# A change to a kernel

A Trainium2 kernel in Tile. Each change is traced through the code before it is run; then its result is given, and at the end why.

## The inputs

From the reference program:

~~~python
D_MODEL = 1024
BATCH = 1
SEQ = 1024
DEPTH = 1
DEC_BATCH = 8
DEC_SEQ = 1
PAST_LEN = 4096
PAGE_SIZE = 128
N_HEADS = 8
HEAD_DIM = 64
D_ATT = N_HEADS * HEAD_DIM
N_IDX_HEADS = 8
IDX_DIM = 64
TOPK_MAX = 256
D_RNN = D_MODEL - D_ATT
N_RNN_BLOCKS = 8
RNN_BLOCK = D_RNN // N_RNN_BLOCKS
CONV_W = 4
LRU_C = 8.0
N_BUCKETS = 32
MAX_DISTANCE = 128
D_FF = 4 * D_MODEL
DN_ALPHA = (2 * DEPTH) ** 0.25
DN_BETA = (8 * DEPTH) ** -0.25
LN_EPS = 1e-5
Q_BLOCK = 128
IN_SIZES = (D_ATT, D_ATT, D_ATT, N_IDX_HEADS * IDX_DIM, IDX_DIM, N_IDX_HEADS, D_RNN, D_RNN)
D_IN = sum(IN_SIZES)
kernel_name = "hymba_dsa_rglru_decoder_step"
_first_inputs = setup_inputs
_narrow_inputs = setup_inputs
~~~

The reference program's inputs, by name, type and shape:

~~~text
x_prompt: float32 [1, 1024, 1024]
x_sample: float32 [8, 1, 1024]
cache_k: float32 [1, 320, 128, 8, 64]
cache_v: float32 [1, 320, 128, 8, 64]
cache_k_idx: float32 [1, 320, 128, 64]
state_h: float32 [1, 8, 512]
state_conv: float32 [1, 8, 3, 512]
page_table: int32 [8, 32]
rel_bias: float32 [32, 8]
w_in: float32 [1, 1024, 3144]
conv_w: float32 [1, 4, 512]
conv_b: float32 [1, 512]
w_a: float32 [1, 8, 64, 64]
b_a: float32 [1, 8, 64]
w_x: float32 [1, 8, 64, 64]
b_x: float32 [1, 8, 64]
lru_lambda: float32 [1, 512]
w_out: float32 [1, 1024, 1024]
ln1_g: float32 [1, 1024]
ln1_b: float32 [1, 1024]
w_up: float32 [1, 1024, 4096]
b_up: float32 [1, 4096]
w_down: float32 [1, 4096, 1024]
b_down: float32 [1, 1024]
ln2_g: float32 [1, 1024]
ln2_b: float32 [1, 1024]
~~~

## The kernel

This version passes the check below. Parts that the changes do not touch are left out, as marked.

~~~python
import math
from contextlib import ExitStack
import numpy as np
import concourse.bass as bass
from concourse import mybir
F32 = mybir.dt.float32
F32R = mybir.dt.float32r
BF = mybir.dt.bfloat16
F16 = mybir.dt.float16
I32 = mybir.dt.int32
U8 = mybir.dt.uint8
U16 = mybir.dt.uint16
AF = mybir.ActivationFunctionType
OP = mybir.AluOpType
AX = mybir.AxisListType
PSUM = bass.MemoryType.PSUM
P = 128
L = 1024
NS = 8
NT = L + NS
D = 1024
KT = 8
H = 8
HD = 64
TOPK = 256
NB = 8
# ... lines 27 to 32 left out
FM = float(np.finfo(np.float32).max)
# ... lines 34 to 97 left out
MOFF = [0]
# ... lines 99 to 137 left out
    for gi, nm in enumerate(("w_a", "w_x")):
# ... lines 139 to 163 left out
def post(r):
# ... lines 165 to 167 left out
    cs = csT.reshape(P, 4, 3, NS).transpose(3, 2, 1, 0).reshape(1, NS, 3, 512)
# ... lines 169 to 178 left out
class Weave:
# ... lines 180 to 183 left out
    SLACK = 0.15
# ... lines 185 to 188 left out
        self.done = {}
        self.slots = {k: [0.0] * n for k, n in slots.items()}
# ... lines 191 to 194 left out
    def fire(self, name):
        self.done[name] = self.now
# ... lines 197 to 199 left out
    def _advance(self, c):
        while True:
            if isinstance(c["wait"], str):
                if c["wait"] not in self.done:
                    return False
                c["ready"] = max(c["ready"], self.done[c["wait"]])
# ... lines 206 to 221 left out
    def run(self, *streams):
        cs = [{"label": lb, "bonus": bo, "gen": g, "ready": 0.0, "wait": None, "cur": None} for lb, bo, g in streams]
        chains = []
        self.free_chains = chains
        while True:
# ... lines 227 to 233 left out
            if not chains:
                if any(c["gen"] is not None for c in cs):
                    raise RuntimeError("blocked on " + ", ".join(f"{c['label']}:{c['wait']}" for c in cs if c["gen"] is not None))
                return
            cand = []
            for ch in chains:
# ... lines 240 to 250 left out
                e, _, tab = e.partition(".")
# ... lines 252 to 256 left out
            _, _, e, t0 = min(cand, key=lambda x: x[3])
            t, ch, e, _ = min((x for x in cand if x[2] == e and x[3] <= t0 + self.SLACK), key=lambda x: (-x[1]["bonus"], x[3]))
# ... lines 259 to 289 left out
def _op(eng, cost, emit=None, acq=(), rel=()):
    return (eng, cost, emit, tuple(acq), tuple(rel))
def _d1(n):
    return 0.07 + n / 960.0
def _d2(n):
    return 0.07 + n / 1920.0
def _dr(n):
    return 0.14 + n / 960.0
def _pe(n):
    return 0.005 + n / 2265.0
def _a(n):
    return 0.09 + n / 1200.0
def _pt(n):
    return 0.17 + n * 2.08e-3
def _ps(n):
    return 0.25 + n * 0.833e-3
def _dma(nbytes):
    return (nbytes / 360e3, 2.0)
def build(tc, I, O, dbg=None, stop=99):
    nc = tc.nc
    ctx = ExitStack()
    V, S, G, T, SY = nc.vector, nc.scalar, nc.gpsimd, nc.tensor, nc.sync
    def split(hi, lo, src, eng_lo=None):
        S.activation(out=hi, in_=src, func=AF.Copy)
        (eng_lo or V).tensor_tensor(out=lo, in0=src, in1=hi.bitcast(F32), op=OP.subtract)
    def dump(name, ap):
        if dbg is not None and name in dbg:
            SY.dma_start(out=dbg[name], in_=ap)
    with ctx:
        ctx.enter_context(tc.manual_schedule())
        p0 = ctx.enter_context(tc.tile_pool(name="p0", bufs=1))
        mm = ctx.enter_context(tc.tile_pool(name="mm", bufs=4, space=PSUM))
        pr = ctx.enter_context(tc.tile_pool(name="pr", bufs=2, space=PSUM))
        uid = [0]
        def nm(s):
            uid[0] += 1
            return f"{s}_{uid[0]}"
        def bank():
            return mm.tile([P, 512], F32, name=nm("bank"), tag="mm")
        def cdma(out, k, rows=P):
# ... lines 330 to 336 left out
        XH = p0.tile([P, KT, NT], F32R, name="XH", tag="XH")
        XL = p0.tile([P, KT, NT], F32R, name="XL", tag="XL")
        p1 = ctx.enter_context(ExitStack())
        p1c = p1.enter_context(tc.tile_pool(name="p1", bufs=1))
# ... lines 341 to 349 left out
        W = Weave(MARK or (lambda *a: None), mm=4, pr=2, t4=3, kf=4, V4=4, raw=2, kp=4, wh=2, wl=2, u2=2, bm=4, qbc=2, mn=4, ml=6, z=12, mv=2, sd=3, rr=4, rx=2, bst=4)
# ... lines 351 to 353 left out
        def C(k, rows=P):
            o, w = _COFF[k]
            return sm[:rows, o:o + w]
        def raw_tile():
            return p0.tile([P, KT, P], F32, name=nm("raw"), tag="raw", bufs=2)
        def g_x():
            def chain(g, c0, n, kp):
# ... lines 361 to 366 left out
                def hi():
                    S.activation(out=XH[:, ks, c0:c0 + n], in_=box["t"], func=AF.Copy)
                def lo():
                    V.tensor_tensor(out=XL[:, ks, c0:c0 + n], in0=box["t"], in1=XH[:, ks, c0:c0 + n].bitcast(F32), op=OP.subtract)
                    if kp == 3:
                        W.fire(f"x{g}")
                    if not g:
                        W.fire(f"x0.{kp}")
# ... lines 375 to 385 left out
        def g_w():
            def chain(i):
# ... lines 388 to 392 left out
                def hi():
                    wh = p1c.tile([P, KT, P], F32R, name=nm("wh"), tag="wh", bufs=2)
                    wl = p1c.tile([P, KT, P], F32R, name=nm("wl"), tag="wl", bufs=2)
                    ws[i] = (wh, wl)
                    S.activation(out=wh, in_=box["r"], func=AF.Copy)
                def lo():
                    wh, wl = ws[i]
                    (V if i < 2 else G).tensor_tensor(out=wl, in0=box["r"], in1=wh.bitcast(F32), op=OP.subtract)
                    W.fire(f"w{i}")
# ... lines 402 to 405 left out
        def group(i, gi, sinks):
            c0, n = GROUPS[gi]
            box = {}
            def mms(k0):
                def f():
                    wh, wl = ws[i]
# ... lines 412 to 431 left out
        def copy(e, out, in_, scale=None):
# ... lines 433 to 456 left out
        def g_proji():
            for t in range(4):
                yield f"w{t}"
                for gi in range(3):
                    if t == 0 and gi:
                        yield f"x{gi}"
                    def hi(eng, gi, c0, n, ps, t=t):
                        m = min(n, L - c0)
                        for e in range(2):
                            S.activation(out=QI[e * 64:e * 64 + 64, 2 * t + e, c0:c0 + m], in_=ps[e * 64:e * 64 + 64, :m], func=AF.Copy)
                    def lo(eng, gi, c0, n, ps, t=t):
                        m = min(n, L - c0)
                        for e in range(2):
                            a, b, h = e * 64, 64 - e * 64, 2 * t + e
                            V.tensor_tensor(out=QI[b:b + 64, h, c0:c0 + m], in0=ps[a:a + 64, :m],
                                            in1=QI[a:a + 64, h, c0:c0 + m].bitcast(F32), op=OP.subtract)
                        if gi == 2:
                            V.tensor_copy(out=qis[:, t, :], in_=ps[:, m:n])
# ... lines 475 to 483 left out
            def alloc():
                kw["k"], kw["w"] = kft("kif"), kft("wif", (8, NT))
            for gi in range(3):
                def s1(eng, gi, c0, n, ps):
                    if gi == 0:
                        alloc()
                    S.activation(out=kw["k"][64:128, c0:c0 + n], in_=ps[64:128, :n], func=AF.Copy)
                    S.activation(out=kw["w"][:, c0:c0 + n], in_=ps[0:8, :n], func=AF.Copy)
                    m = min(n, L - c0)
                    for a in (64, 0):
                        S.activation(out=KI[a:a + 64, 0, c0:c0 + m], in_=kw["k"][64:128, c0:c0 + m], func=AF.Copy)
                def s2(eng, gi, c0, n, ps):
                    m = min(n, L - c0)
                    for a in (64, 0):
                        V.tensor_tensor(out=KI[a:a + 64, 1, c0:c0 + m], in0=kw["k"][64:128, c0:c0 + m],
                                        in1=KI[64:128, 0, c0:c0 + m].bitcast(F32), op=OP.subtract)
                    if gi == 2:
                        V.tensor_copy(out=kis[64:128, :], in_=ps[64:128, m:n])
                        V.tensor_copy(out=kis[0:64, :], in_=ps[64:128, m:n])
                        SY.dma_start(out=O["kiT"], in_=kw["k"][64:128, :])
                        W.fire("ki")
# ... lines 505 to 513 left out
        CUT = {1: (128, 0), 2: (256, 0), 3: (384, 0), 4: (512, 0), 5: (384, 256), 6: (512, 256), 7: (512, 384), 8: (512, 512)}
        def g_idx():
# ... lines 516 to 525 left out
            for qb in range(NB - 1, 1, -1):
                n = (qb + 1) * P
                n0, n1 = CUT[qb + 1]
                for h in range(H):
                    box = {}
                    def mms(box=box, qb=qb, h=h, n0=n0, n1=n1):
                        pt = pr.tile([P, 2, 512], F32, name=nm("pair"), tag="pr")
# ... lines 533 to 540 left out
                    def relu(box=box, n=n, n0=n0, n1=n1):
                        rl = t4("rl", (P, L))
                        box["rl"] = rl
                        pt = box["pt"]
# ... lines 545 to 605 left out
                V.tensor_copy(out=ptb, in_=bx["pb"])
# ... lines 607 to 622 left out
                def f():
                    pc, hf = u // 2, u % 2
                    kp = bx["KB"][u // 2 % 2][:, (u % 2) * 512:(u % 2) * 512 + 512]
                    kps[u] = kp
                    G.indirect_dma_start(out=kp, out_offset=None, in_=I["cki"],
                                         in_offset=bass.IndirectOffsetOnAxis(ap=idx[:, hf, pc:pc + 1], axis=0))
# ... lines 629 to 695 left out
        def MXt():
            if "t" not in mx:
                mx["t"] = p0.tile([P, KT, NT], F32, name="MX", tag="MX")
            return mx["t"]
# ... lines 700 to 738 left out
        def g_rg():
            yield "lam"
            for t in range(4):
# ... lines 742 to 744 left out
                def c1():
# ... lines 746 to 748 left out
                    def f():
                        xc = tl["xc"]
                        V.scalar_tensor_tensor(out=xc[:, :L], in0=xr[:, j:j + L], scalar=cwv[:, t, j:j + 1], in1=xc[:, :L],
                                               op0=OP.mult, op1=OP.add)
                        V.scalar_tensor_tensor(out=xc[:, L:], in0=sc_s[:, t, j, :], scalar=cwv[:, t, j:j + 1], in1=xc[:, L:],
                                               op0=OP.mult, op1=OP.add)
# ... lines 755 to 801 left out
        kf = {}
# ... lines 803 to 810 left out
        def g_proj():
# ... lines 812 to 950 left out
        mk = {}
        ACNT = (5, 4)
        def g_sel():
            I16 = mybir.dt.int16
            Fp, kbp, m32 = (sm1(x, I32, 6) for x in ("Fp", "kbp", "m32"))
            cnt, gp, thr, fl, cq, cp, L1, L2 = (sm1(x, F32, 6) for x in ("cnt", "gp", "thr", "fl", "cq", "cp", "L1", "L2"))
# ... lines 957 to 983 left out
            for i in ALL[::-1]:
                n = (i + 3) * P
                b2 = {}
                def first(i=i):
# ... lines 988 to 1073 left out
        def g_pb():
            for e in ["sidx", "mk"] + [f"rg{t}" for t in range(4)]:
                yield e
            yield [_op("SP", 0.01, open_pb)], 1
        pbc = None
        def open_pb():
# ... lines 1080 to 1082 left out
            pbc = p1.enter_context(tc.tile_pool(name="pb", bufs=1))
            W.fire("pb")
        def pbt(name, shape, dt=F32):
            return pbc.tile(list(shape), dt, name=nm(name))
        def u2(name, shape, dt=F32):
            return pbc.tile(list(shape), dt, name=nm(name), tag="u2", bufs=2,
                            padded_shape=[shape[0], 512] if len(shape) == 2 else None)
        def smb(name, dt=F32, w=1, rows=P):
            return pbc.tile([rows, w], dt, name=nm(name))
        gsc = tc.dram_tile([P, H, 384], F32, name="gsc")
        gtd = tc.dram_tile([H, 384], F32, name="gtd")
        def g_bias():
# ... lines 1095 to 1108 left out
            def s2():
                SY.dma_start(out=gsc, in_=gtd.unsqueeze(0).to_broadcast([P, H, 384]))
                for h in range(H):
                    W.fire(f"gs{h}")
# ... lines 1113 to 1116 left out
        def g_kv():
            def chain(what, b):
                def f():
                    if what == "ck":
                        q_ = pbc.tile([P, 512], F32, name=nm("qbc"), tag="qbc", bufs=2)
                        SY.dma_start(out=q_, in_=qdr[b:b + 1, :].broadcast_to([P, 512]))
                        kgs["q", b] = q_
                    t = p1c.tile([P, 2, 512], F32, name=nm("kg"), tag="wl", bufs=2)
                    for n in range(2):
                        G.indirect_dma_start(out=t[:, n, :], out_offset=None, in_=I[what],
                                             in_offset=bass.IndirectOffsetOnAxis(ap=pbs["row"][:, b, n:n + 1], axis=0))
                    kgs[what, b] = t
# ... lines 1129 to 1135 left out
        def g_sattn():
# ... lines 1137 to 1177 left out
            def rank(b):
                b2 = {}
                def v1():
# ... lines 1181 to 1184 left out
                    cs = slice(b * 32, (b + 1) * 32)
# ... lines 1186 to 1205 left out
            def c1():
# ... lines 1207 to 1223 left out
                def f():
                    bx["ps"] = bank()
                    for j in range(4):
                        T.transpose(bx["ps"][0:8, j * P:(j + 1) * P], src(j), ident)
# ... lines 1228 to 1267 left out
            def kq(b):
                def f():
                    kg, qb_ = kgs["ck", b], kgs.pop(("q", b))
                    G.tensor_tensor(out=kg, in0=kg, in1=qb_.unsqueeze(1).to_broadcast([P, 2, 512]), op=OP.mult)
                def r():
                    kg = kgs.pop(("ck", b))
                    V.tensor_reduce(out=LG[:, b].rearrange("p n h -> p (n h)"), in_=kg.rearrange("p n (h d) -> p (n h) d", d=64),
                                    axis=AX.X, op=OP.add)
                    W.fire(f"lg{b}")
                return [_op("POOL", _pt(1024), f, [], ["qbc"]), _op("DVE", _d1(1024), r, [], ["wl"])]
# ... lines 1278 to 1280 left out
            for b in range(8):
                yield f"lg{b}"
# ... lines 1283 to 1289 left out
            def e1():
                V.tensor_tensor(out=LG.rearrange("p b n h -> p (b n) h"), in0=LG.rearrange("p b n h -> p (b n) h"), in1=bia, op=OP.subtract)
# ... lines 1292 to 1298 left out
            def e3():
                V.scalar_tensor_tensor(out=LP[:, 1, :].rearrange("p (a b) -> p a b", b=8), in0=bx["ps"][:, 0:8].unsqueeze(1).to_broadcast([P, 8, 8]),
                                       scalar=BIG, in1=LP[:, 1, :].rearrange("p (a b) -> p a b", b=8), op0=OP.mult, op1=OP.add)
                for j in range(4):
                    V.tensor_tensor(out=prd[:, 0, j, :], in0=MXt()[:, j, L:NT], in1=ksT[:, j, :], op=OP.mult)
# ... lines 1304 to 1315 left out
            def e5():
# ... lines 1317 to 1319 left out
                V.tensor_tensor(out=nl[:, 1:2], in0=nl[:, 1:2], in1=nl[:, 0:1], op=OP.subtract)
# ... lines 1321 to 1323 left out
            def e6():
                S.activation(out=LS, in_=LS, func=AF.Exp, scale=-1.0, bias=nl[:, 2:3], accum_out=nl[:, 3:4])
# ... lines 1326 to 1329 left out
            yield [_op("DVE", 0.6, e1), _op("PE", 0.1, e2, ["mm"]), _op("DVE", 1.2, e3, [], ["mm"]), _op("PE", 0.5, e4, ["mm"]),
# ... lines 1331 to 1334 left out
            def f1():
                G.memset(on64, 1.0)
# ... lines 1337 to 1339 left out
            def f2():
                bx["PT"] = PT = u2("PT", (P, 2, 4, 32))
                G.memset(PT[:, :, :, 16:32], 0.0)
# ... lines 1343 to 1353 left out
            yield [_op("PE", 0.2, f1, ["mm"]), _op("DVE", 0.4, f2, ["u2"], ["mm"]), _op("PE", 0.1, f3, ["mm"]), _op("DVE", 0.2, f4, [], ["mm"])], 4
            def pvm(b):
                def f():
                    if b % 4 == 0:
                        bx["o"] = bank()
                    vg = kgs.pop(("cv", b))
                    for n in range(2):
                        for j in range(4):
                            T.matmul(bx["o"][32 * j:32 * j + 32, b % 4 * P:(b % 4 + 1) * P], bx["PT"][:, n, j, :], vg[:, n, j * P:(j + 1) * P],
                                     start=(n == 0), stop=(n == 1))
# ... lines 1364 to 1371 left out
            def h3(r):
                def f():
                    for e in range(2):
                        ps = slice(e * 64, (e + 1) * 64)
                        for k in range(4):
                            b = 4 * r + k
                            o = k * P + e * 8 + b
                            V.tensor_tensor(out=MXt()[ps, 0:4, L + b], in0=bx["ps"][ps, o:o + 97:32], in1=PN[ps, :, b], op=OP.add)
                    dump("MXs", MXt()[:, 0:4, L:NT])
                return f
            for r in range(2):
                for b in range(4 * r, 4 * r + 4):
                    yield f"cv{b}"
                    yield [_op("PE", 0.6, pvm(b), [] if b % 4 else ["mm"], ["wl"])], 1
                yield [_op("ACT|DVE", {"ACT": _a(512), "DVE": _d1(512)}, h1, ["u2"], ["mm"]), _op("PE", 0.45, h2, ["mm"], ["u2"]),
                       _op("DVE", 0.6, h3(r), [], ["mm", "u2"] if r else ["mm"])], 3
        sts, bns, left, lgs, rrs = {}, {}, {}, {}, {}
        def ring(j, qb, e):
            return "wh" if ((j * NB + (qb if j < 3 else NB - 1 - qb)) * 2 + e) % 5 in (1, 3) else "t4"
        zsc = tc.dram_tile([2, NT, 512], F32, name="zsc")
# ... lines 1392 to 1398 stand in the diff
                b2["r"] = raw_tile()
                SY.dma_start(out=b2["r"], in_=I["wout"][r].rearrange("p (k m) -> p k m", k=KT))
                b2["f"] = b2["r"].rearrange("p k m -> p (k m)")
            def l1():
                S.activation(out=hi(), in_=b2["f"], func=AF.Copy)
            def l2(eng):
                (V if eng == "DVE" else G).tensor_tensor(out=lo(), in0=b2["f"], in1=hi().bitcast(F32), op=OP.subtract)
                W.fire(ev)
            return [_op("SP", 0.06, l0, ["raw"]), _op("DMA", _dma(524288)), _op("ACT", _a(1024), l1), _op("DVE|POOL", {"DVE": _d1(1024), "POOL": _pt(1024)}, l2, [], ["raw"])]
# ... lines 1408 to 1414 stand in the diff
                yield "fill0" if hf else "proj"
                for j in range(2):
                    stacks(j)
# ... lines 1418 to 1424 stand in the diff
        NT4 = 2
        def g_fill():
            def chain(hf, i):
                c0, n = TILES[i]
                tag = "t4" if hf == 0 and i < NT4 else "kf"
                b2 = {}
                def ld():
                    b2["o"] = t4("zo", tag=tag, bufs=3 if tag == "t4" else 4)
                    SY.dma_start(out=b2["o"][:n, 0:512], in_=I["x"][c0:c0 + n, hf * 512:(hf + 1) * 512])
                def sh():
                    b2["t"] = p1c.tile([P, TW], F32R, name=nm("ms"), tag=tag, bufs=3 if tag == "t4" else 4)
                    b2["h"] = b2["t"][:, 0:512].rearrange("p (k c) -> p k c", k=4)
                    b2["l"] = b2["t"][:, 512:1024].rearrange("p (k c) -> p k c", k=4)
                    S.activation(out=b2["h"][:, :, :n], in_=MXt()[:, 4:8, c0:c0 + n], func=AF.Copy)
                def sl(eng):
                    (V if eng == "DVE" else G).tensor_tensor(out=b2["l"][:, :, :n], in0=MXt()[:, 4:8, c0:c0 + n],
                                                             in1=b2["h"][:, :, :n].bitcast(F32), op=OP.subtract)
# ... lines 1442 to 1449 stand in the diff
                    if i == 8:
                        W.fire(f"fill{hf}")
                def ev():
                    o = b2["o"][:n, 0:512]
                    V.scalar_tensor_tensor(out=o, in0=o, scalar=ALPHA, in1=b2["ps"][:n, :], op0=OP.mult, op1=OP.add)
                def st():
                    SY.dma_start(out=zsc[hf, c0:c0 + n, :], in_=b2["o"][:n, 0:512])
                return [_op("SP", 0.06, ld, [tag]), _op("ACT", _a(4 * n), sh, [tag]), _op("DVE|POOL", {"DVE": _d1(4 * n), "POOL": _pt(4 * n)}, sl),
                        _op("PE", 12 * _pe(512), m, ["mm"], [tag]), _op("DVE", _d1(512), ev, [], ["mm"]),
                        _op("SP", 0.06, st), _op("DMA", _dma(n * 2048), None, [], [tag])]
            for hf in range(2):
                for q in range(2):
                    yield f"wr{hf}{q}"
                for i in range(9):
                    yield chain(hf, i), 4, B_FILL[hf * 3 + i // 3]
        used = {}
        B_ST = (1.05, 6.0, 1.15, 2.5)
        B_FILL = (5.5, 1.2, 5.5, 3.0, 5.5, 3.35)
        B_WR = (5.5, -2.0)
# ... lines 1469 to 1573 stand in the diff
                        rrs[j, qb] = pbc.tile([P, 2], F32, name=nm("rr"), tag="rr", bufs=4)
# ... lines 1575 to 1584 stand in the diff
                        V.tensor_tensor_reduce(out=lg[:, 0:far], in0=pf[:, 0:far], in1=mk["t"][:, MOFF[qb]:MOFF[qb] + far],
                                               scale=1.0, scalar=mn[:, 0:1], op0=OP.add, op1=OP.min, accum_out=mn[:, 1:2])
# ... lines 1587 to 1595 stand in the diff
                    last = q4 + 4 > qb
                    def tr(q4=q4, c=c):
                        b2["tp", q4] = bank()
                        for s_ in range(c):
                            T.transpose(b2["tp", q4][:, s_ * P:(s_ + 1) * P], b2["lg"][:, (q4 + s_) * P:(q4 + s_ + 1) * P], ident)
                    def ev(eng, q4=q4, c=c, last=last):
                        copy(eng, b2["lg"][:, q4 * P:(q4 + c) * P], b2["tp", q4][:, :c * P])
                        if last:
                            W.fire(f"p{j}{qb}{e}")
# ... lines 1605 to 1617 stand in the diff
                b2 = {}
                def rc():
                    b2["rx"] = pbc.tile([P, P], F32, name=nm("rx"), tag="rx", bufs=2)
                    V.reciprocal(out=rrs[j, qb], in_=rrs[j, qb])
                def rb(eng):
                    copy(eng, b2["rx"].rearrange("p (e d) -> p e d", e=2), rrs[j, qb].unsqueeze(2).to_broadcast([P, 2, HD]))
                def rm():
                    b2["po"] = bank()
                    T.matmul(b2["po"][:, P:2 * P], b2["rx"], ident, start=True, stop=True)
                def rs(eng):
                    copy(eng, b2["rx"], b2["po"][:, P:2 * P])
                def pvm():
                    po = b2["po"]
                    for sb in range(qb + 1):
                        for e in range(2):
                            h = 2 * j + e
                            T.matmul(po[e * HD:(e + 1) * HD, 0:P], VV[sb // 2][:, sb % 2, h * HD:(h + 1) * HD],
                                     lgs[j, qb, e][:, sb * P:(sb + 1) * P], start=(sb == 0), stop=(sb == qb))
                def fin():
                    V.tensor_tensor(out=MXt()[:, j, qb * P:(qb + 1) * P], in0=b2["po"][:, 0:P], in1=b2["rx"], op=OP.mult)
                return [_op("DVE", 0.08, rc, ["rx"]), _op("ACT|DVE", {"ACT": 0.2, "DVE": 0.2}, rb, [], ["rr"]), _op("PE", 0.33, rm, ["mm"]), _op("ACT|DVE", {"ACT": 0.2, "DVE": 0.2}, rs),
                        _op("PE", 0.27 * (qb + 1), pvm, [], [ring(j, qb, e) for e in range(2)]), _op("DVE", 0.2, fin, [], ["mm", "rx"])]
            for j in range(4):
                for qb in (range(NB) if j < 3 else range(NB - 1, -1, -1)):
                    for e in range(2):
                        yield f"p{j}{qb}{e}"
# ... lines 1644 to 1651 stand in the diff
        if stop <= 4:
            return
        p2 = ctx.enter_context(tc.tile_pool(name="p2", bufs=1))
        X1H = p2.tile([P, KT, NT], F32R, name="X1H")
        X1L = p2.tile([P, KT, NT], F32R, name="X1L")
        eps = p2.tile([P, 1], F32, name="eps")
        V.memset(eps, EPS)
        zt = {}
        def zt_(name, dt=F32):
            return p2.tile([P, 512], dt, name=nm(name), tag="z", bufs=12)
        def mlt(name, shape, dt=F32):
            return p2.tile(list(shape), dt, name=nm(name), tag="ml", bufs=6, padded_shape=[P, 512] if len(shape) == 2 else None)
        def norm_ops(box, halves, rows, acq=(), rel=()):
            def f1():
                bst = p2.tile([P, 2, 6], F32, name=nm("bst"), tag="bst", bufs=4)
                box["mv"] = p2.tile([P, 2], F32, name=nm("mv"), tag="mv", bufs=2)
                for g in range(2):
                    V.bn_stats(out=bst[:rows, g, :], in_=halves(g))
                V.bn_aggr(out=box["mv"][:rows], in_=bst[:rows])
            def f2():
                box["sd"] = p2.tile([P, 2], F32, name=nm("sd"), tag="sd", bufs=3)
                S.activation(out=box["sd"][:rows, 0:1], in_=box["mv"][:rows, 1:2], func=AF.Sqrt, bias=eps[:rows])
            def f3():
                sd, mv = box["sd"], box["mv"]
                V.reciprocal(out=sd[:rows, 0:1], in_=sd[:rows, 0:1])
                V.scalar_tensor_tensor(out=sd[:rows, 1:2], in0=mv[:rows, 0:1], scalar=-1.0, in1=sd[:rows, 0:1], op0=OP.mult, op1=OP.mult)
            return [_op("DVE", 1.4, f1, ["mv"]), _op("ACT.sqrt", 0.25, f2, ["sd"]), _op("DVE", 0.27, f3, [], ["mv"])]
        def g_out():
            def chain(i):
                c0, n = TILES[i]
                b2 = {}
                def ld(hf):
                    def f():
                        zt[hf, i] = zt_("z")
                        SY.dma_start(out=zt[hf, i][:n], in_=zsc[hf, c0:c0 + n, :])
                        W.fire(f"zz{hf}{i}")
                    return f
                def sh():
                    b2["h"] = mlt("mh", (P, 4, P), F32R)
                    S.activation(out=b2["h"][:, :, :n], in_=MX[:, 0:4, c0:c0 + n], func=AF.Copy)
                def sl():
                    b2["l"] = mlt("ml", (P, 4, P), F32R)
                    V.tensor_tensor(out=b2["l"][:, :, :n], in0=MX[:, 0:4, c0:c0 + n], in1=b2["h"][:, :, :n].bitcast(F32), op=OP.subtract)
                    W.fire(f"os{i}")
                def m(hf):
                    def f():
                        b2["ps", hf] = ps = bank()
                        for k in range(4):
                            r, cs = hf * 2 + k // 2, slice((k % 2) * 512, (k % 2 + 1) * 512)
                            T.matmul(ps[:n, :], b2["h"][:, k, :n], sts[0][:, r, cs], start=(k == 0), stop=False)
                            T.matmul(ps[:n, :], b2["h"][:, k, :n], sts[0][:, 4 + r, cs], start=False, stop=False)
                            T.matmul(ps[:n, :], b2["l"][:, k, :n], sts[0][:, r, cs], start=False, stop=(k == 3))
                        if hf:
                            W.fire(f"om{i}")
                    return f
                def v(hf):
                    def f():
                        z = zt[hf, i]
                        V.tensor_tensor(out=z[:n], in0=z[:n], in1=b2["ps", hf][:n, :], op=OP.add)
                        W.fire(f"z{hf}{i}")
                    return f
                e = 12 * _pe(512)
                lz = [[_op("SP", 0.06, ld(hf), ["z"]), _op("DMA", _dma(n * 2048))] for hf in range(2)]
                sp = [_op("ACT", _a(4 * n), sh, ["ml"]), _op("DVE", _d1(4 * n), sl, ["ml"])]
                mm_ = [[_op("PE", e, m(hf), ["mm"], ["ml", "ml"] if hf else []), _op("DVE", _d1(512), v(hf), [], ["mm"])] for hf in range(2)]
                return lz, sp, mm_
            chs = [chain(i) for i in range(9)]
# ... lines 1719 to 1734 left out
        def g_ln1():
            def chain(i):
                c0, n = TILES[i]
                b2 = {}
                def a1():
                    for g in range(2):
                        z = zt[g, i][:n]
                        S.activation(out=z, in_=z, func=AF.Identity, scale=b2["sd"][:n, 0:1], bias=b2["sd"][:n, 1:2])
                def t1():
                    b2["tp"] = pr.tile([P, 2, 512], F32, name=nm("pair"), tag="pr")
# ... lines 1745 to 1747 left out
                def x1(eng):
                    def f():
                        if eng == "DVE":
                            b2["x1"] = [mlt("x1", (P, 4, P)) for _ in range(2)]
                        tv = b2["tp"].rearrange("p a (m q) -> p (a m) q", q=P)
                        for m in range(0 if eng == "DVE" else 1, 8, 2):
                            g_, b_ = pv("ln1g")[:, m:m + 1], pv("ln1b")[:, m:m + 1]
                            if eng == "ACT":
                                S.activation(out=b2["x1"][m // 4][:, m % 4, :n], in_=tv[:, m, :n], func=AF.Identity, scale=g_, bias=b_)
                            else:
                                V.tensor_scalar(out=b2["x1"][m // 4][:, m % 4, :n], in0=tv[:, m, :n], scalar1=g_, scalar2=b_, op0=OP.mult, op1=OP.add)
                    return f
                def hi():
                    for q in range(2):
                        S.activation(out=X1H[:, q * 4:q * 4 + 4, c0:c0 + n], in_=b2["x1"][q][:, :, :n], func=AF.Copy)
                def lo():
                    for q in range(2):
                        V.tensor_tensor(out=X1L[:, q * 4:q * 4 + 4, c0:c0 + n], in0=b2["x1"][q][:, :, :n],
                                        in1=X1H[:, q * 4:q * 4 + 4, c0:c0 + n].bitcast(F32), op=OP.subtract)
                    W.fire(f"x1_{i}")
                def al():
                    for q in range(2):
                        G.tensor_scalar(out=MX[:, q * 4:q * 4 + 4, c0:c0 + n], in0=b2["x1"][q][:, :, :n], scalar1=ALPHA, scalar2=1.0,
                                        op0=OP.mult, op1=OP.mult)
                    W.fire(f"mx{i}")
                return norm_ops(b2, lambda g: zt[g, i][:n], n) + [
                    _op("ACT", 1.41, a1, [], ["sd"]), _op("PE", 0.9, t1, ["pr"], ["z", "z"]), _op("DVE", 1.22, x1("DVE"), ["ml", "ml"]),
                    _op("ACT", 1.33, x1("ACT"), [], ["pr"]), _op("ACT", _a(1024), hi), _op("DVE", _d1(1024), lo),
                    _op("POOL", _ps(1024), al, [], ["ml", "ml"])]
# ... lines 1777 to 1785 left out
        def g_mlw():
            def chain(c, i):
                b2 = {}
                def l0():
# ... lines 1790 to 1792 left out
                    src = I["wup"][2 * c + i] if i < 2 else I["wdown"][2 * c + i - 2]
# ... lines 1794 to 1815 left out
        def g_mlp():
            def up(c, gi, f):
                c0, n = (GROUPS if c < NCH - 1 else LAST)[gi]
                b2 = {}
                def m():
# ... lines 1821 to 1823 left out
                    for k in range(KT):
                        wh = wt[:, 2 * f, k * P:(k + 1) * P]
                        wl = wt[:, 2 * f + 1, k * P:(k + 1) * P]
# ... lines 1827 to 1843 left out
            def down(c, gi, m):
                c0, n = (GROUPS if c < NCH - 1 else LAST)[gi]
                b2 = {}
                def mm_():
                    ps = bank()
                    b2["ps"] = ps
                    for f in range(2):
                        wh = wts[c][:, 4 + 2 * f, m * P:(m + 1) * P]
                        wl = wts[c][:, 5 + 2 * f, m * P:(m + 1) * P]
# ... lines 1853 to 1898 left out
        def g_ln2(part):
            E4, E5 = "DVE|POOL", "DVE|DVE"
            def chain(i, gi):
# ... lines 1902 to 1905 left out
                def tm(q):
                    def f():
# ... lines 1908 to 1911 left out
                        cs = slice(q * 512, (q + 1) * 512)
                        for f in range(2):
                            hh, hl = hid[c, gi, f]
                            wh, wl = wts[c][:, 4 + 2 * f, cs], wts[c][:, 5 + 2 * f, cs]
# ... lines 1916 to 1923 left out
                    def f():
                        if q == 0:
                            b2["bst"] = p2.tile([P, 2, 6], F32, name=nm("bst"), tag="bst", bufs=4)
                            b2["tp"] = pr.tile([P, 2, 512], F32, name=nm("pair"), tag="pr")
                        for m in range(4):
                            T.transpose(tp(q)[:n, m * P:(m + 1) * P], MX[:, q * 4 + m, c0:c0 + n], ident)
                    return f
                def st(q):
                    def f():
                        V.bn_stats(out=b2["bst"][:n, q, :], in_=tp(q)[:n, :])
                        if q:
                            b2["mv"] = p2.tile([P, 2], F32, name=nm("mv"), tag="mv", bufs=2)
                            V.bn_aggr(out=b2["mv"][:n], in_=b2["bst"][:n])
                    return f
                def a1(q):
                    def f():
                        b2["y"] = late["t"][:, 2 + i % 6, 0:D]
                        S.activation(out=b2["y"][:n, q * 512:(q + 1) * 512], in_=tp(q)[:n, :], func=AF.Identity,
                                     scale=b2["sd"][:n, 0:1], bias=b2["sd"][:n, 1:2])
                    return f
                def aff(q, r):
                    def f(eng):
                        cs = slice(q * 512, (q + 1) * 512)
                        y = b2["y"][:n, cs]
                        (G if eng == "POOL" else V).tensor_tensor(out=y, in0=y, in1=late["t"][:n, r, cs], op=OP.add if r else OP.mult)
                        if r:
                            SY.dma_start(out=O["y"][c0:c0 + n, cs], in_=y)
# ... lines 1951 to 1953 left out
                if gi in TM:
                    last = c0 + n == sum(LAST[gi])
                    first = [_op("PE", 2.5, tm(0), ["mm", "bst"]), _op("DVE", 0.6, st(0))]
                    ops = [_op("PE", 2.5, tm(1), ["mm"], ["z"] * 4 if last else [])]
                else:
                    first = [_op("PE", 0.45, t1(0), ["pr", "bst"]), _op("DVE", 0.6, st(0))]
                    ops = [_op("PE", 0.45, t1(1))]
                ops += [_op("DVE", 0.8, st(1), ["mv"], ["bst"])] + norm_ops(b2, None, n)[1:] + [
                    _op("ACT", 0.66, a1(0), [], ["mm"] if gi in TM else []), _op("ACT", 0.66, a1(1), [], ["mm" if gi in TM else "pr", "sd"])]
# ... lines 1963 to 1967 left out
            for gi, (g0, gn) in enumerate(LAST):
                cs = []
# ... lines 1970 to 1978 left out
                if gi in TM:
# ... lines 1980 to 1985 left out
                    for i in tiles:
                        first, ops = chain(i, gi)
# ... lines 1988 to 1999 left out
        gz, gs, gm = g_out()
        W.run(("mlw", 0.3, g_mlw()), ("out", 1.3, gz), ("out", 3.0, gs), ("out", 1.5, gm), ("ln1", 2.3, g_ln1()), ("mlp", -0.45, g_mlp()), ("ln2", 0.35, g_ln2(0)), ("ln2", 0.35, g_ln2(1)))
_INS = ["x", "xT", "win", "wout", "wup", "wdown", "bd", "pv", "ln2", "rb", "rbT", "ck", "cv", "cki", "pt", "consts"]
def kernel(**inputs):
# ... lines 2004 to 2008 left out
    I, O, arrays = {}, {}, {}
    for name in _INS:
        a = arr[name]
        arrays["in_" + name] = a
        I[name] = nc.dram_tensor("in_" + name, a.shape, mybir.dt.from_np(a.dtype), kind="ExternalInput").ap()
# ... lines 2014 to 2019 left out
~~~

## The check

Each version is built for the chip and then run in the instruction-level simulator with its race detector on. The run must end, and the outputs must be finite and agree with the reference within bounds. A version can fail by a data race, a semaphore race, a deadlock, NaN or inf, wrong values, a read of memory that it has not written, or a refusal by the build. The simulator fills memory that was never written with NaN and refuses most reads of bytes that still belong to an earlier tile. Tile gives a tile its slot at its first write; tiles of one tag take their slots in the order in which the code first writes them, while other ready work may be reordered; a deadlock over slots is found when the kernel is built.

## Change 1, to the kernel above

~~~diff
--- before.py
+++ after.py
@@ -1392,7 +1392,7 @@
         TILES = [(i * P, P) for i in range(8)] + [(L, NS)]
         def stacks(j):
             if j not in sts:
-                sts[j] = sts[j - 2] if j > 1 else p0.tile([P, 8, NT], F32R, name=nm("st"), tag=("XH", "XL")[j])
+                sts[j] = p0.tile([P, 8, NT], F32R, name=nm("st"), tag=("XH", "XL")[j])
         def wchain(r, hi, lo, ev):
             b2 = {}
             def l0():
@@ -1408,7 +1408,7 @@
         def g_wr():
             yield "w24"
             for hf in range(2):
-                cs = [wchain(hf * 4 + 2 + q, lambda q=q: sts[0][:, 6 + q, 0:1024], lambda q=q: sts[1][:, 6 + q, 0:1024], f"wr{hf}{q}")
+                cs = [wchain(hf * 4 + 2 + q, lambda q=q: sts[0][:, 4 + q, 0:1024], lambda q=q: sts[0][:, 6 + q, 0:1024], f"wr{hf}{q}")
                       for q in range(2)]
                 for c in cs:
                     yield c[:2], 2
@@ -1418,7 +1418,7 @@
                 for c in cs:
                     yield c[2:], 1, B_WR[hf]
         def g_wo():
-            yield "qk2"
+            yield "qk0"
             yield "fill1"
             for r in range(4):
                 yield wchain(r // 2 * 4 + r % 2, lambda r=r: sts[0][:, r, 0:1024], lambda r=r: sts[0][:, 4 + r, 0:1024], f"wo{r}"), 1
@@ -1442,8 +1442,8 @@
                 def m():
                     b2["ps"] = ps = bank()
                     for k in range(4):
-                        wh = sts[0][:, 6 + k // 2, (k % 2) * 512:(k % 2 + 1) * 512]
-                        wl = sts[1][:, 6 + k // 2, (k % 2) * 512:(k % 2 + 1) * 512]
+                        wh = sts[0][:, 4 + k // 2, (k % 2) * 512:(k % 2 + 1) * 512]
+                        wl = sts[0][:, 6 + k // 2, (k % 2) * 512:(k % 2 + 1) * 512]
                         T.matmul(ps[:n, :], b2["h"][:, k, :n], wh, start=(k == 0), stop=False)
                         T.matmul(ps[:n, :], b2["h"][:, k, :n], wl, start=False, stop=False)
                         T.matmul(ps[:n, :], b2["l"][:, k, :n], wh, start=False, stop=(k == 3))
@@ -1469,105 +1469,107 @@
         B_AT = (2.45, 2.45, 2.45, 2.45)
         B_PV = (6.2, 4.05, 4.2, 3.2)
         B_SA = (3.75, 1.75)
+        def slot(j, i):
+            return sts[1 if j else 0][:, i + (4 if j == 2 else 0)]
         def g_stack():
-            def chains(j, e, c0, c1, cnt):
-                h = 2 * j + e
-                a, b = e * 64, 64 - e * 64
+            def chains(j, c0, c1, cnt):
                 n = c1 - c0
-                src = kf[j][a:a + 64, c0:c1]
-                qsrc = MXt()[a:a + 64, j, c0:c1]
+                src = kf[j][:, c0:c1]
+                qsrc = MXt()[:, j, c0:c1]
                 def t(i):
-                    return sts[j][:, i, c0:c1]
+                    return slot(j, i)[:, c0:c1]
                 def done():
                     cnt[0] += 1
-                    if cnt[0] == 4:
-                        W.fire(f"st{j}{e}{c0}")
+                    if cnt[0] == 2:
+                        W.fire(f"st{j}{c0}")
                 def use():
                     used[j] = used.get(j, 0) + 1
-                    if used[j] == 8:
+                    if used[j] == 2:
                         W.slots["kf"].append(W.now)
-                def alloc():
-                    stacks(j)
-                def bnew():
-                    if j not in bns:
-                        bns[j] = pbc.tile([P, 2, 256], F32, name=nm("bn"), tag="bn", bufs=2)
-                def s0():
-                    bnew()
-                    SY.dma_start(out=bns[j][:, e, :], in_=bass.AP(tensor=gsc.tensor, offset=gsc[0, h].offset + 127, ap=[[H * 384 - 1, P], [1, 256]]))
-                def s1():
-                    alloc()
-                    S.activation(out=t(2 * e)[a:a + 64], in_=src, func=AF.Copy)
-                def s2():
-                    V.tensor_tensor(out=t(2 * e + 1)[a:a + 64], in0=src, in1=t(2 * e)[a:a + 64].bitcast(F32), op=OP.subtract)
-                    use()
-                def s3():
-                    S.activation(out=t(4 + e)[a:a + 64], in_=qsrc, func=AF.Copy)
-                def dup(eng, i, src_):
-                    out = t(i)[b:b + 64]
-                    if eng == "ACT":
-                        S.activation(out=out, in_=src_, func=AF.Copy)
-                    elif eng == "POOL":
-                        G.tensor_scalar(out=out, in0=src_, scalar1=1.0, scalar2=1.0, op0=OP.mult, op1=OP.mult)
-                    else:
-                        V.tensor_copy(out=out, in_=src_)
-                    done()
-                def s4(eng):
-                    dup(eng, 2 * e, src)
-                    use()
-                def s5():
-                    V.tensor_tensor(out=t(4 + e)[b:b + 64], in0=qsrc, in1=t(4 + e)[a:a + 64].bitcast(F32), op=OP.subtract)
-                    done()
-                def s6(eng):
-                    dup(eng, 2 * e + 1, t(2 * e + 1)[a:a + 64].bitcast(F32))
-                res = [[_op("ACT", _a(n), s1), _op("DVE", _d1(n), s2), _op("DVE|ACT", {"DVE": _d2(n), "ACT": _a(n)}, s6)],
-                       [_op("POOL|ACT", {"POOL": _ps(n), "ACT": _a(n)}, s4)],
-                       [_op("ACT", _a(n), s3), _op("DVE", _d1(n), s5)]]
-                if c0 == 0:
-                    res.insert(0, [_op("SP", 0.1, s0), _op("DMA", _dma(131072), done)])
-                else:
-                    cnt[0] = 1
+                def hi(i, src_):
+                    return lambda: S.activation(out=t(i), in_=src_, func=AF.Copy)
+                def lo(i, src_):
+                    def f():
+                        V.tensor_tensor(out=t(i), in0=src_, in1=t(i - 1).bitcast(F32), op=OP.subtract)
+                        done()
+                        if i == 1:
+                            use()
+                    return f
+                res = [[_op("ACT", _a(n), hi(0, src)), _op("DVE", _d1(n), lo(1, src))],
+                       [_op("ACT", _a(n), hi(2, qsrc)), _op("DVE", _d1(n), lo(3, qsrc))]]
                 return res
             yield "pb"
             for j in range(4):
+                if j == 3:
+                    yield "qk1"
+                for e in ("q", "k", "proj"):
+                    yield e
+                if not j:
+                    stacks(0)
+                    stacks(1)
+                for ch in chains(j, 0, 256, [0]):
+                    yield ch, 1, B_ST[0 if j else 1]
+                for ch in chains(j, 256, L, [0]):
+                    yield ch, 1, B_ST[2 if j else 3]
+        def g_bn():
+            def chain(j):
+                def s0():
+                    bns[j] = pbc.tile([P, 2, 256], F32, name=nm("bn"), tag="bn", bufs=2)
+                    for e in range(2):
+                        SY.dma_start(out=bns[j][:, e, :], in_=bass.AP(tensor=gsc.tensor, offset=gsc[0, 2 * j + e].offset + 127, ap=[[H * 384 - 1, P], [1, 256]]))
+                return [_op("SP", 0.2, s0), _op("DMA", _dma(262144), lambda: W.fire(f"bn{j}"))]
+            yield "pb"
+            yield "gs0"
+            for j in range(4):
                 if j >= 2:
                     yield f"qk{j - 2}"
-                first = []
-                for e in range(2):
-                    yield f"gs{2 * j + e}"
-                    cs = chains(j, e, 0, 256, [0])
-                    yield cs[0], 1
-                    first += cs[1:]
-                for e in ("q", "k", "proj"):
-                    yield e
-                for ch in first:
-                    yield ch, 1, B_ST[0 if j else 1]
-                for e in range(2):
-                    for ch in chains(j, e, 256, L, [0]):
-                        yield ch, 1, B_ST[2 if j else 3]
+                yield chain(j), 1
+        pts, bms = {}, {}
+        def g_qk():
+            def chain(j, qb):
+                n = (qb + 1) * P
+                n0, n1 = CUT[qb + 1]
+                near = min(256, n)
+                def bias(e):
+                    def f():
+                        bm = pbc.tile([P, 256], F32, name=nm("bm"), tag="bm", bufs=4)
+                        G.tensor_tensor(out=bm[:, 256 - near:], in0=bns[j][:, e, 256 - near:],
+                                        in1=mk["t"][:, MOFF[qb + 1] - near:MOFF[qb + 1]], op=OP.add)
+                        bms[j, qb, e] = bm
+                    return f
+                def qk():
+                    ts = [pr.tile([P, 2, 512], F32, name=nm("pair"), tag="pr") for _ in range(2 if n1 else 1)]
+                    pts[j, qb] = ts
+                    for ci, (s0, sn) in enumerate(((0, n0), (n0, n1))):
+                        if sn:
+                            for r in range(4):
+                                for e in range(2):
+                                    rows = slice(e * 64, e * 64 + 64)
+                                    out = ts[e][:, ci, :sn] if n1 else ts[0][:, e, :sn]
+                                    T.matmul(out, slot(j, 2 + r // 2)[rows, qb * P:(qb + 1) * P], slot(j, r % 2)[rows, s0:s0 + sn],
+                                             start=(r == 0), stop=(r == 3))
+                    left[j] = left.get(j, 8) - 1
+                    if not left[j]:
+                        W.fire(f"qk{j}")
+                    W.fire(f"qk{j}{qb}")
+                return [_op("POOL", _pt(near), bias(0), ["bm"]), _op("POOL", _pt(near), bias(1), ["bm"]),
+                        _op("PE", sum(4 * _pe(max(x, 256)) for x in (n0, n1) if x), qk, ["pr"] * (2 if n1 else 1))]
+            yield "v"
+            for j in range(4):
+                for qb in (range(NB) if j < 3 else range(NB - 1, -1, -1)):
+                    yield f"bn{j}"
+                    yield f"st{j}0"
+                    if qb > 1:
+                        yield f"st{j}256"
+                    yield chain(j, qb), 2, B_AT[j]
         def g_att():
             def chain(j, qb, e):
                 n = (qb + 1) * P
-                n0, n1 = CUT[qb + 1]
+                n1 = CUT[qb + 1][1]
                 tag = ring(j, qb, e)
                 near = min(256, n)
                 far = n - near
                 b2 = {}
-                def bias():
-                    b2["bm"] = pbc.tile([P, 256], F32, name=nm("bm"), tag="bm", bufs=4)
-                    G.tensor_tensor(out=b2["bm"][:, 256 - near:], in0=bns[j][:, e, 256 - near:],
-                                    in1=mk["t"][:, MOFF[qb + 1] - near:MOFF[qb + 1]], op=OP.add)
-                def qk():
-                    st = sts[j]
-                    pt = pr.tile([P, 2, 512], F32, name=nm("pair"), tag="pr")
-                    b2["pt"] = pt
-                    for ci, (s0, sn) in enumerate(((0, n0), (n0, n1))):
-                        if sn:
-                            for r in range(2):
-                                T.matmul(pt[:, ci, :sn], st[:, 4 + e, qb * P:(qb + 1) * P], st[:, 2 * e + r, s0:s0 + sn],
-                                         start=(r == 0), stop=(r == 1))
-                    left[j] = left.get(j, 16) - 1
-                    if not left[j]:
-                        W.fire(f"qk{j}")
                 def logits():
                     lg = p1c.tile([P, L], F32, name=nm("lg"), tag=tag, bufs=2 if tag == "wh" else 3, padded_shape=[P, L if tag == "wh" else TW])
                     if (j, qb) not in rrs:
@@ -1575,10 +1577,15 @@
                     lgs[j, qb, e] = lg
                     mn = pbc.tile([P, 4], F32, name=nm("mn"), tag="mn", bufs=4)
                     b2["lg"], b2["mn"] = lg, mn
-                    pt = b2["pt"]
-                    pf = pt.rearrange("p a b -> p (a b)")
-                    nsrc = pt[:, 1, 0:256] if n == 640 else pf[:, far:n]
-                    V.tensor_tensor_reduce(out=lg[:, far:n], in0=nsrc, in1=b2["bm"][:, 256 - near:], scale=1.0, scalar=FM,
+                    bm = bms.pop((j, qb, e))
+                    if n1:
+                        pt = pts[j, qb][e]
+                        pf = pt.rearrange("p a b -> p (a b)")
+                        nsrc = pt[:, 1, 0:256] if n == 640 else pf[:, far:n]
+                    else:
+                        pf = pts[j, qb][0][:, e, :]
+                        nsrc = pf[:, far:n]
+                    V.tensor_tensor_reduce(out=lg[:, far:n], in0=nsrc, in1=bm[:, 256 - near:], scale=1.0, scalar=FM,
                                            op0=OP.add, op1=OP.min, accum_out=mn[:, 0:1])
                     b2["m"] = mn[:, 0:1]
                     if far:
@@ -1587,9 +1594,7 @@
                         b2["m"] = mn[:, 1:2]
                 def ex():
                     S.activation(out=b2["lg"][:, :n], in_=b2["lg"][:, :n], func=AF.Exp, scale=-1.0, bias=b2["m"], accum_out=rrs[j, qb][:, e:e + 1])
-                ops = [_op("POOL", _pt(near), bias, ["bm"]),
-                       _op("PE", sum(2 * _pe(max(x, 256)) for x in (n0, n1) if x), qk, ["pr"]),
-                       _op("DVE", _dr(near) + (_dr(far) if far else 0), logits, [tag, "mn"] + (["rr"] if e == 0 else []), ["pr", "bm"]),
+                ops = [_op("DVE", _dr(near) + (_dr(far) if far else 0), logits, [tag, "mn"] + (["rr"] if e == 0 else []), ["bm"] + (["pr"] if n1 or e else [])),
                        _op("ACT.exp", 0.28 + n / 1200.0, ex, [], ["mn"])]
                 for q4 in range(0, qb + 1, 4):
                     c = min(4, qb + 1 - q4)
@@ -1605,13 +1610,10 @@
                     ops.append(_op("PE", 0.11 * c, tr, ["mm"]))
                     ops.append(_op("ACT|DVE", {"ACT": _a(c * P), "DVE": _d1(c * P)}, ev, [], ["mm"]))
                 return ops
-            yield "v"
             for j in range(4):
                 for qb in (range(NB) if j < 3 else range(NB - 1, -1, -1)):
+                    yield f"qk{j}{qb}"
                     for e in range(2):
-                        yield f"st{j}{e}0"
-                        if qb > 1:
-                            yield f"st{j}{e}256"
                         yield chain(j, qb, e), 1, B_AT[j]
         def g_pv():
             def chain(j, qb):
@@ -1644,8 +1646,8 @@
                     yield chain(j, qb), 1, B_PV[j]
         W.run(("w", 5.55, g_w()), ("x", 7.5, g_x()), ("projI", 8.0, g_warm()), ("projI", 3.0, g_proji()), ("idx", 2.15, g_idx()), ("sIdx", 3.3, g_sidx()),
               ("sIdx", -1.4, g_fetch()), ("lam", 1.0, g_lam()), ("rg", 3.0, g_rg()), ("sSel", 2.55, g_ssel()), ("sel", 1.0, g_sel()),
-              ("qkv", 0.0, g_proj()), ("pb", 9.0, g_pb()), ("bias", 0.0, g_bias()), ("stack", 3.5, g_stack()), ("wout", 0.35, g_wr()), ("wout", 0.85, g_wo()), ("fill", 6.0, g_fill()),
-              ("sAttn", 0.6, g_sattn()), ("sAttn", 1.9, g_kv()), ("attn", 2.95, g_att()), ("attn", 4.2, g_pv()))
+              ("qkv", 0.0, g_proj()), ("pb", 9.0, g_pb()), ("bias", 0.0, g_bias()), ("stack", 3.5, g_bn()), ("stack", 3.5, g_stack()), ("wout", 0.35, g_wr()), ("wout", 0.85, g_wo()), ("fill", 6.0, g_fill()),
+              ("sAttn", 0.6, g_sattn()), ("sAttn", 1.9, g_kv()), ("attn", 2.95, g_qk()), ("attn", 2.95, g_att()), ("attn", 4.2, g_pv()))
         MX = MXt()
         dump("MX", MX)
         p1.close()
~~~

### Trace

1. Hunks in order.
 - `stacks`: `sts[0]`/`sts[1]` take tags XH/XL, with no aliases for 2 and 3.
 - `g_wr`: its targets become planes 4–5 (hi) and 6–7 (lo) of `sts[0]`.
 - `g_wo`: waits on `qk0` instead of `qk2`.
 - `g_fill` `m`: reads the moved planes.
 - `slot`, `g_stack`: four planes per pair j, full 128 partitions, events `st{j}{c0}`, kf release at a count of 2.
 - `g_bn`: new stream for the `bn` tiles (2 slots).
 - `g_qk`: new stream with bias (tag bm) and 64-row matmuls into one or two `pr` tiles.
 - `g_att`: starts at logits and reads `pts`/`bms`.
 - `W.run`: gains two streams.

2. Planes. `slot(0,i)` is `sts[0]` planes 0–3, `slot(1,i)` is `sts[1]` 0–3, `slot(2,i)` is `sts[1]` 4–7, and `slot(3,i)` is `sts[1]` 0–3 again. `g_wr`'s output weights use `sts[0]` 4–7, which no pair uses. Can j=3 overwrite j=1's keys? `if j == 3: yield "qk1"` puts its writes after the last j=1 matmul, and Tile then adds the WAR wait.

3. First writes to XH and XL. Stack writes follow `yield e` for q, k and proj; `g_wr` follows `"proj"`. These are the same gates as before, so the projections that read the old tiles have been emitted.

4. `g_wo` writes planes r and 4+r, r=0..3. Planes 0–3 were last read by j=0 matmuls, closed by `yield "qk0"`. Planes 4–7 were last read by fill matmuls, closed by `yield "fill1"`. Is anything else left in `sts[0]`? Pair 2 no longer lives there, so dropping `qk2` is consistent. `g_out` reads `sts[0]` planes r and 4+r, exactly what `g_wo` wrote. In `g_fill`, k=0..3 gives planes 4,4,5,5 and 6,6,7,7, matching q=0,1 in `g_wr`.

5. Stack contents. hi(0) and lo(1) split `kf[j]`; hi(2) and lo(3) split q. Each lo calls `done`, so `cnt` reaches 2 and `st{j}0` fires; columns 256:L use a fresh `[0]`. `use` runs only when `i == 1`, once per column range, so 2 is the correct kf count; hi(0) precedes lo(1) in its chain, so no kf read follows the release. Both VectorE inputs now start at partition 0.

6. Arithmetic. r=0..3 gives (q plane, k plane) = (2,0), (2,1), (3,0), (3,1): hi·hi, hi·lo, lo·hi, lo·lo. The old full-array pair formed the same four products through duplicated halves. Head 2j is in rows 0–63 and 2j+1 in rows 64–127, as the removed `a = e * 64` shows. Both operands start at the same row, 0 or 64, and the Trainium skill's tensor engine page allows tile rows at 0/32/64/96.

7. Row tiles and banks. The Trainium skill's PSUM page says that two row tiles writing one bank × quadrant at once collide. Do e=0 and e=1 meet? For n ≤ 512 the outputs are `ts[0][:, e, :sn]`; a pair tile is 2 × 2048 B, so e selects the bank. For larger n, `ts[e]` are separate tiles. Within one bank all four matmuls share a row tile, and only one accumulation group is open, with `start=(r == 0)`. No collision follows.

8. Logits indexing. n=128: near=128, far=0, reading `pf[:,0:128]`. n=512: far=256, reading 256:512 and 0:256 of bank e. n=640: CUT is (384,256), so near is `pt[:,1,0:256]` and far is 0:384. n=1024: far=768, near 768:1024. Every range was written. `pf` is bound on both branches. `bm` comes from `bms`, filled by bias ops that precede qk in its chain, and `yield f"qk{j}{qb}"` precedes the pop.

9. `pr` accounting. With n1, qk takes two and each logits op releases one. Without n1, it takes one and e=1 releases it. Could e=1 be emitted before e=0, releasing too early? Yields such as the four-op list with `, 4` and the three-op list with `, 3` suggest that the number is the count of ops issued before the stream goes on. The att chain gives 1 and its first op is now logits, so e=0 goes first. The code that interprets the number is left out.

10. Deadlock over `pr`. `g_qk` yields 2, so the next chain may open while qk waits. At j=0, qb=7 needs two pairs and (1,0) needs one: can (1,0) take the sole free pair, with `g_att` then waiting for qk07? While one pair is free, (0,6) e=1 still holds a bm and a pair; (0,7) holds two bm. Only one of 4 bm remains, and (1,0) must issue two biases before its qk. Its second bm comes from the logits that also frees the second pair, so qk07 becomes eligible no later than qk10. The 4→3 step at j=3 has the same counts. The cycle does not form.

11. Whether the weave tests a doubled name for two free slots is left out; `["ml", "ml"]` is already acquired that way in `x1`, with six slots.

12. `bn`. For j=2, `yield "qk0"` follows all j=0 biases, since bias precedes qk in each chain; so slot reuse waits only on instructions already emitted. `gs0` stands for all heads: `s2` fires every `gs{h}` after one DMA. `bn{j}` gates bias, replacing the removed DMA count.

13. MX overwrite. `fin` for qb=0 writes q columns 0:128, perhaps before `st{j}256` is emitted. That range is 256:L, and for qb>1 the qk waits on `st{j}256`, so no unread q is lost.

14. Removed waits. `yield "v"` moved to `g_qk`, and `g_att` is gated through `qk{j}{qb}`, hence `g_pv` too. `left` starts at 8, one per qb, so `qk{j}` fires at the eighth. Names such as `qk0` and `qk00` differ.

15. Forecast. No printed line yields a fault. The riskiest new access is the pair of row-tiled groups, closed by `ts[e][:, ci, :sn] if n1 else ts[0][:, e, :sn]`. The residual risk is the unseen weave handling of two `pr` slots. A pass is expected.

Verdict before the run: it passes the check (chance of passing: 77 in 100).

### Result

The version passed the check. It also gave the right result on a Trainium2 chip.

## Why change 1 passed

A near version deadlocked:

~~~text
DeadlockException: Deadlock detected!
Tile bn_546_4691 (needed by I-4692, InstDMACopy from kernel.py::1493) is waiting for a slot of tag 'bn' of pool 'pb' (bufs=2); all of that tag's slots are held by bn_476_4047, bn_540_4669.
If the tiles on a line above must be live at the same time, raise bufs= for their tag or give some of them another tag.
  line 2020, in kernel: with _tile.TileContext(nc) as tc:
~~~

From that version to this one (the hunks that bear on the fault; 2 others are left out):

~~~diff
--- before.py
+++ after.py
@@ -1487,10 +1487,4 @@
                     if used[j] == 2:
                         W.slots["kf"].append(W.now)
-                def s0(e):
-                    def f():
-                        if j not in bns:
-                            bns[j] = pbc.tile([P, 2, 256], F32, name=nm("bn"), tag="bn", bufs=2)
-                        SY.dma_start(out=bns[j][:, e, :], in_=bass.AP(tensor=gsc.tensor, offset=gsc[0, 2 * j + e].offset + 127, ap=[[H * 384 - 1, P], [1, 256]]))
-                    return f
                 def hi(i, src_):
                     return lambda: S.activation(out=t(i), in_=src_, func=AF.Copy)
@@ -1504,9 +1498,4 @@
                 res = [[_op("ACT", _a(n), hi(0, src)), _op("DVE", _d1(n), lo(1, src))],
                        [_op("ACT", _a(n), hi(2, qsrc)), _op("DVE", _d1(n), lo(3, qsrc))]]
-                if c0 == 0:
-                    for e in range(2):
-                        res.insert(e, [_op("SP", 0.1, s0(e)), _op("DMA", _dma(131072), done)])
-                else:
-                    cnt[0] = 2
                 return res
             yield "pb"
@@ -1514,9 +1503,4 @@
                 if j == 3:
                     yield "qk1"
-                for e in range(2):
-                    yield f"gs{2 * j + e}"
-                first = chains(j, 0, 256, [0])
-                for e in range(2):
-                    yield first[e], 1
                 for e in ("q", "k", "proj"):
                     yield e
@@ -1524,8 +1508,21 @@
                     stacks(0)
                     stacks(1)
-                for ch in first[2:]:
+                for ch in chains(j, 0, 256, [0]):
                     yield ch, 1, B_ST[0 if j else 1]
                 for ch in chains(j, 256, L, [0]):
                     yield ch, 1, B_ST[2 if j else 3]
+        def g_bn():
+            def chain(j):
+                def s0():
+                    bns[j] = pbc.tile([P, 2, 256], F32, name=nm("bn"), tag="bn", bufs=2)
+                    for e in range(2):
+                        SY.dma_start(out=bns[j][:, e, :], in_=bass.AP(tensor=gsc.tensor, offset=gsc[0, 2 * j + e].offset + 127, ap=[[H * 384 - 1, P], [1, 256]]))
+                return [_op("SP", 0.2, s0), _op("DMA", _dma(262144), lambda: W.fire(f"bn{j}"))]
+            yield "pb"
+            yield "gs0"
+            for j in range(4):
+                if j >= 2:
+                    yield f"qk{j - 2}"
+                yield chain(j), 1
         pts, bms = {}, {}
         def g_qk():
@@ -1561,4 +1558,5 @@
             for j in range(4):
                 for qb in (range(NB) if j < 3 else range(NB - 1, -1, -1)):
+                    yield f"bn{j}"
                     yield f"st{j}0"
                     if qb > 1:
~~~

The easiest place to break was the `bn` ring: four tiles, one per head pair, share `bufs=2`. A third tile can be written only once one of the two slots is free; here that is after every reader of the first, since pair 0's bias ops come before pair 1's.

In the near version `s0` sat in `g_stack`. Its printed lines hold back only pair 3, by `if j == 3: yield "qk1"`, so pair 2's `bn` DMA could be emitted while pair 0's bias ops were still to come. The message shows this: `bn_546_4691`, needed by an `InstDMACopy`, waits for tag `bn`, and both slots are held by `bn_476_4047` and `bn_540_4669`. These are likely pairs 2, 0 and 1; the message does not name pairs.

Here `g_bn` yields `qk{j - 2}` for `j >= 2`. In `g_qk` both bias ops precede `qk` in a chain, and `qk{j}` fires at the eighth chain, so all 16 readers of the old tile are already emitted. `yield f"bn{j}"` keeps each bias behind its own load. The kernel before the change had the same `qk{j - 2}` gate inside `g_stack`.

Moving it out also keeps it from delaying pair 2's planes, which sit alone in `sts[1]` 4–7. The rule on slots comes from the message and the stated tile behaviour.

The trace in hindsight. The forecast was right. Step 12 decided it: `yield "qk0"` follows all pair-0 biases, which is the very gate whose absence deadlocked the near version. Step 9's order of e=0 before e=1 rests on a guess at the yield number, and step 10 builds on that reading; step 11 leaves the two-slot test to unseen code. The build settles that this order gives no slot cycle over `pr` or `bm`, but not that the reading of the number was correct. The simulator and chip results agree with steps 6 to 8 on the row-tiled products, banks and ranges.

To carry over. When a load into a two-slot tag moves to another stream, check that the stream emits it only after every reader of the tile two places earlier has been emitted, and that its own readers wait for its new event.
